# A change to a kernel

A Trainium2 kernel in raw Bass for eight cores. Each change is traced through the code before it is run; then its result is given, and at the end why.

## The inputs

From the reference program:

~~~python
D_MODEL = 1024
BATCH = 16
SEQ = 256
DEPTH = 2
DEC_BATCH = 8
DEC_SEQ = 2048
GRID_W = 64
CHUNK = 64
H_A = 4
DK_A = 128
DV_A = 128
D_A = H_A * DV_A
H_B = 4
DK_B = 128
DV_B = 128
D_B = H_B * DV_B
D_MIX = D_A + D_B
D_FF = 2816
ROPE_BASE = 10000.0
EPS = 1e-6
GATE_FLOOR = 1e-12
IN_SIZES = [H_A * DK_A, H_A * DK_A, H_A * DK_A, D_A, D_A, H_B * DK_B, H_B * DK_B, D_B, D_B]
IN_OFFSETS = [int(v) for v in np.cumsum(IN_SIZES)[:-1]]
D_IN = int(sum(IN_SIZES))
def setup_inputs(seed: int = 0) -> dict:
    key = jax.random.key(seed)
    ks = jax.random.split(key, 20)
    nrm = lambda k, shape, s: jax.random.normal(k, shape, jnp.float32) * s
    base_logit = jnp.log(2.0 ** (5.0 + jnp.arange(H_B, dtype=jnp.float32)) - 1.0)
    return {
        "x_prompt": nrm(ks[0], (BATCH, SEQ, D_MODEL), 1.0),
        "x_sample": nrm(ks[1], (DEC_BATCH, DEC_SEQ, D_MODEL), 1.0),
        "state_hgrn": nrm(ks[2], (DEC_BATCH, DEPTH, 2, H_A, DK_A, DV_A), 0.5),
        "state_ret": nrm(ks[3], (DEC_BATCH, DEPTH, 2, H_B, DK_B, DV_B), 0.5),
        "c": nrm(ks[4], (DEC_BATCH, D_MODEL), 1.0),
        "c_ctx": nrm(ks[5], (D_MODEL,), 1.0),
        "ada_w": nrm(ks[6], (DEPTH, D_MODEL, 6 * D_MODEL), 0.5 * D_MODEL ** -0.5),
        "ada_b": nrm(ks[7], (DEPTH, 6 * D_MODEL), 0.02),
        "norm_mix": 1.0 + nrm(ks[8], (DEPTH, D_MODEL), 0.05),
        "norm_ffn": 1.0 + nrm(ks[9], (DEPTH, D_MODEL), 0.05),
        "w_in": nrm(ks[10], (DEPTH, D_MODEL, D_IN), D_MODEL ** -0.5),
        "hgrn_lb_logits": nrm(ks[11], (DEPTH, 2, H_A * DK_A), 1.0),
        "hgrn_norm": 1.0 + nrm(ks[12], (DEPTH, D_A), 0.05),
        "ret_decay_logit": base_logit[None, None, :] + nrm(ks[13], (DEPTH, 2, H_B), 0.1),
        "ret_norm": 1.0 + nrm(ks[14], (DEPTH, D_B), 0.05),
        "w_out": nrm(ks[15], (DEPTH, D_MIX, D_MODEL), D_MIX ** -0.5),
        "w_up": nrm(ks[16], (DEPTH, D_MODEL, 2 * D_FF), D_MODEL ** -0.5),
        "w_down": nrm(ks[17], (DEPTH, D_FF, D_MODEL), D_FF ** -0.5),
        "norm_final": 1.0 + nrm(ks[18], (D_MODEL,), 0.05),
    }
~~~

## The kernel

This version passes the check below. Parts that the changes do not touch are left out, as marked.

~~~python
import numpy as np
from contextlib import ExitStack
import concourse.bass as bass
import concourse.mybir as mybir
from concourse.bass_utils import run_bass_kernel_spmd
F32 = mybir.dt.float32
BF16 = mybir.dt.bfloat16
AF = mybir.ActivationFunctionType
ALU = mybir.AluOpType
AX = mybir.AxisListType
NCORES = 8
L = 2
D = 1024
KC = 8
# ... lines 15 to 17 left out
TB = 512
NBLK = 5
T = TB * NBLK
SEQP = 256
SEQS = 2048
# ... lines 23 to 31 left out
P_HN = 168
P_RN = 176
P_RD = 184
NPAR = 200
C_M64 = 0
# ... lines 37 to 59 left out
ORDER1 = ((4, 3, 2, 1, 0), (0, 1, 2, 3, 4))
ORDER2 = ((0, 1, 2, 3, 4), (4, 3, 2, 1, 0))
# ... lines 62 to 64 left out
W_H = 0
W_R = 16384
W_HV = 28672
W_RV = 32768
# ... lines 69 to 71 left out
        self.engine = engine
        self.passed = {}
    def wait_ge(self, sem, value):
        if value > self.passed.get(sem.name, 0):
            self.engine.wait_ge(sem, value)
            self.passed[sem.name] = value
# ... lines 78 to 88 left out
def item(j):
    n, i = divmod(j, 5)
    return n % 2, n // 2, i
class Slot:
    def __init__(self, t):
        self.proj, self.gate, self.first, self.second, self.out = (self.at(t - k) for k in (0, 1, 2, 6, 7))
        self.copy, self.end = self.at(t - 3), self.at(t - 8)
# ... lines 96 to 102 left out
    return [(0, 16 + i) if i < 32 else (1, i - 32) for i in (2 * t, 2 * t + 1)]
def slot_groups(l, t):
    w = Slot(t)
    g = []
    if w.proj is not None:
        kind, h, i = item(w.proj)
        rope = ORDER1[l][i] > 0
        if kind == 0:
            g += [(("zf", l, w.proj), "A"), (("zb", l, w.proj), "A")]
        else:
# ... lines 113 to 129 stand in the diff
        g += [(("v0", l, w.gate), by), (("v1", l, w.gate), by)]
    if w.out is not None:
        g.append((("ss", l, w.out), "A"))
    for la, j in ada_of(l, t):
        g.append((("ada", la, j), "D"))
    return g
def layer_steps(l):
    steps = []
    for t in range(44):
        steps.append(("slot", t))
        if l == 1 and t == 0:
            steps.append(("last_norm", 0))
    steps += [("slot", 44), ("out", 0), ("slot", 45), ("norm2", 0), ("up", 0, 0, 11), ("slot", 46),
              ("up", 0, 11, NFF), ("slot", 47)]
    for i in range(NBLK):
        if i > 0:
            steps.append(("up", i, 0, NFF))
# ... lines 147 to 169 left out
    C = Counts()
# ... lines 171 to 294 left out
    kind, h, i = item(s)
    return (l * 4 + h) * 4 + len([b for b in ORDER1[l][:i] if b > 0])
def build_program():
# ... lines 298 to 318 left out
    C, FREE = count_events()
    LOADS = ring_loads()
    es = ExitStack()
    with es:
# ... lines 323 to 329 left out
        RH = sb("rh_s", [128, 30720], BF16)
        Qm = [RH[:, d * T:(d + 1) * T] for d in range(2)]
        Km = [RH[:, (2 + d) * T:(3 + d) * T] for d in range(2)]
        Vh = RH[:, 10240:15360].rearrange("p (c k) -> p c k", k=256)
        R1h = RH[:, 15360:20480].rearrange("p (c k) -> p c k", k=128)
        def rhf(off, n):
            return RH[:, off:off + 2 * n].bitcast(F32)
        SG = [rhf(20480 + d * 4096, TB) for d in range(2)]
        LN = [rhf(20480 + d * 4096 + 1024, TB) for d in range(2)]
        BB = [rhf(20480 + d * 4096 + 2048, TB) for d in range(2)]
# ... lines 340 to 347 stand in the diff
        qr, kr = RR[:, 0:T], RR[:, T:2 * T]
        Vr = RR[:, 5120:10240].rearrange("p (c k) -> p c k", k=256)
        R1r = RR[:, 10240:12800].rearrange("p (c k) -> p c k", k=128)
        rw = RR[:, 12800:14848].rearrange("p (t k c) -> p t k c", t=2, c=128)
        rvw = RR[:, 14848:16896].rearrange("p (k c) -> p k c", c=256)
        xbuf = [RH[:, 22528:30720].bitcast(F32).rearrange("p (k t) -> p k t", t=TB)]
        xbuf += [RR[:, 8192 * i:8192 * i + 8192].bitcast(F32).rearrange("p (k t) -> p k t", t=TB) for i in range(2)]
        hw = sb("hw_s", [128, 3, KC, 128], BF16)
        hvw = sb("hvw_s", [128, KC, 256], BF16)
        gw = [sb("gw%d_s" % k, [128, KC, 128], BF16) for k in range(2)]
        KT = {2: sb("kt2_s", [128, 4, 128], BF16), 3: sb("kt3_s", [128, 4, 128], BF16)}
        US = {2: sb("u2_s", [128, 9 * 128], F32), 3: sb("u3_s", [128, 9 * 128], F32)}
        U = {k: US[k][:, :].rearrange("p (c k) -> p c k", k=128) for k in US}
        gate = [US[2][:, 0:TB], US[2][:, TB:2 * TB]]
# ... lines 362 to 367 left out
        sqh = sb("sqh_s", [128, TB], BF16)
        rsh = sb("rsh_s", [128, TB], F32)
        sgg = sb("sgg_s", [128, TB], F32)
        och = sb("och_s", [128, TB], BF16)
        ro = sb("ro_s", [128, 4096], BF16)
        rope = [ro[:, 2048 * i:2048 * i + 2048].bitcast(F32).rearrange("p (a t) -> p a t", a=2) for i in range(2)]
        oc = ro[:, :].rearrange("p (k t) -> p k t", t=TB)
# ... lines 375 to 381 left out
        par = sb("par_s", [128, NPAR], F32)
        cst = sb("cst_s", [128, NCST], F32)
        ident = sb("ident_bf", [128, 128], BF16)
        rmat = sb("rmat_bf", [128, 128], BF16)
# ... lines 386 to 395 left out
        mA = sb("mid_s", [128, 2, 40], F32)
        eA = sb("end_s", [128, 2, 43], F32)
# ... lines 398 to 402 left out
        pO = ps("pO", [128, 512], F32)
# ... lines 404 to 418 left out
        def cs(c0, n=128):
            return cst[:, c0:c0 + n]
# ... lines 421 to 426 left out
        def rev(ap):
            return ap[:, ::-1]
        def c3(ap):
            return ap.rearrange("p (c t) -> p c t", t=64)
# ... lines 431 to 448 left out
        def epos(c):
            return c + 1 if c < 8 else c + 2
# ... lines 451 to 474 left out
        prev_o = before([k[1] for k in C.of if k[0] == "o"])
        hgrn_items = [(l, j) for l in range(L) for j in range(NITEM) if item(j)[0] == 0]
        ret_items = [(l, j) for l in range(L) for j in range(NITEM) if item(j)[0] == 1]
        prev_hgrn, prev_ret = before(hgrn_items), before(ret_items)
# ... lines 479 to 500 left out
        def tensor_program(pe):
            pw = Waiter(pe)
# ... lines 503 to 508 left out
            def wait_bank(key):
                a, d = FREE[key]
                pw.wait_ge(s["pj_act"], a)
                pw.wait_ge(s["pj_dve"], d)
                return bank(key)
            def project(w, src, key, nk=KC):
                po = wait_bank(key)
                for kc in range(nk):
                    i = pe.matmul(po[:, :], lhsT=w[:, kc, :], rhs=src[:, kc, :], start=(kc == 0), stop=(kc == nk - 1))
                i.then_inc(s["pj_full"], 1)
            def ada(l, j, w):
                po = wait_bank(("ada", l, j))
# ... lines 521 to 530 left out
            def values(l, j):
# ... lines 532 to 535 left out
                for half in range(2):
                    key = ("v%d" % half, l, j)
                    po = wait_bank(key)
# ... lines 539 to 544 left out
            def transposes(l, j, stage):
                kind, h, i = item(j)
                d, b = stage_of(l, j, stage)
                key = ("t%d" % stage, l, j)
                j1 = j if stage == 2 else s1_item(l, j)
                if kind == 0:
                    pw.wait_ge(s["Km"], C("Km", (l, j1, d)))
                else:
                    pw.wait_ge(s["kr"], C("kr", (l, j1)))
                src = Km[d] if kind == 0 else kr
                wait_bank(key)
                for c in range(4):
                    m = pe.transpose(bank16(key)[:, c, :], src[:, b * TB + c * 128:b * TB + (c + 1) * 128], ident[:, :])
                m.then_inc(s["pj_full"], 1)
            def state_sums(l, j, stage):
                kind, h, i = item(j)
                d, b = stage_of(l, j, stage)
                v = (Vh if kind == 0 else Vr)[:, b * 4:b * 4 + 4, (h % 2) * 128:(h % 2) * 128 + 128]
                pw.wait_ge(s["pj_act"], C("pj_act", ("t%d" % stage, l, j)))
                if kind == 1 and b > 0:
                    pw.wait_ge(s["pj_dve"], C("pj_dve", vkey(l, j, b, 1)))
                else:
                    pw.wait_ge(s["pj_act"], C("pj_act", vkey(l, j, b, 1)))
                if kind == 1 and b == 0:
                    v = Vp[:, :, (h % 2) * 128:(h % 2) * 128 + 128]
                if (l, j, stage) in prev_chain:
                    pw.wait_ge(s["ch"], C("ch", prev_chain[(l, j, stage)]))
                for c in range(n_chunks(kind)):
                    if kind == 0:
                        q, p0 = c // 2, 64 * (c % 2)
                        m = pe.matmul(pchunk(c), lhsT=KT[stage][p0:p0 + 64, q, :], rhs=v[p0:p0 + 64, q, :],
                                      start=True, stop=True)
                    else:
                        m = pe.matmul(pchunk(c), lhsT=KT[stage][:, c, :], rhs=v[:, c, :], start=True, stop=True)
                m.then_inc(s["p%d" % stage], 1)
            def scores(l, j):
# ... lines 581 to 583 left out
                if kind == 1:
                    pw.wait_ge(s["kr"], C("kr", (l, j1)))
                    pw.wait_ge(s["qr"], C("qr", (l, j1)))
                    po = wait_bank(("a", l, j))
# ... lines 588 to 597 left out
                for d in range(2):
                    for c in range(4):
# ... lines 600 to 605 left out
                        for g in range(2):
                            e0 = 64 * g + 32 - late
# ... lines 608 to 611 left out
            def outputs(l, j):
                kind, h, i = item(j)
                b = ORDER2[l][i]
                d1 = FIRST_DIR[l]
                v = (Vh if kind == 0 else Vr)[:, b * 4:b * 4 + 4, (h % 2) * 128:(h % 2) * 128 + 128]
                if (l, j) in prev_o:
                    pw.wait_ge(s["oc"], C("oc", prev_o[(l, j)]))
                if kind == 0:
                    pw.wait_ge(s["am"], C("am", (l, j, 1)))
                else:
                    pw.wait_ge(s["pj_dve"], C("pj_dve", ("a", l, j)))
                    pw.wait_ge(s["qd"], C("qd", (l, j, 1)))
                    pw.wait_ge(s["pj_dve"], C("pj_dve", vkey(l, j, b, 1)))
                pw.wait_ge(s["R2"], C("R2", (l, s1_item(l, j))))
                for c in range(4):
                    for d in range(2 if kind == 0 else 1):
                        pe.matmul(pO[:, c * 128:(c + 1) * 128], lhsT=v[:, c, :], rhs=Am[d][:, c, :],
                                  start=(c == 0 and d == 0), stop=False)
                n = n_chunks(kind)
                w = TB // n
                R1 = (R1h if kind == 0 else R1r)[:, b * n:(b + 1) * n, :]
                for stage, d in ((2, d1), (3, 1 - d1)):
                    if stage == 3:
                        pw.wait_ge(s["R3"], C("R3", (l, j)))
                    for c in range(n):
                        R = R1 if stage == 2 else R3
                        q = blk(Qm[d], b) if kind == 0 else Qd[d]
                        m = pe.matmul(pO[:, c * w:(c + 1) * w], lhsT=R[:, c if d == 0 else n - 1 - c, :],
                                      rhs=q[:, c * w:(c + 1) * w], start=False, stop=(stage == 3 and c == n - 1))
                m.then_inc(s["o"], 1)
            def slot(l, t):
                w = Slot(t)
                if w.proj is not None:
                    j = w.proj
                    kind, h, i = item(j)
                    b = ORDER1[l][i]
                    hb = hT[:, :, b * TB:(b + 1) * TB]
                    if t < 5:
                        pw.wait_ge(s["h"], C("h", (("n1", 0, i) if l == 0 else ("nn", 0, i), KC - 1)))
                    if kind == 0:
                        pw.wait_ge(hw_in, 16 * (l * 4 + h + 1))
                        project(hw[:, 1, :, :], hb, ("zf", l, j))
                        project(hw[:, 2, :, :], hb, ("zb", l, j))
                    else:
                        pw.wait_ge(rw_in, 16 * (l * 4 + h + 1))
                        project(rw[:, 0, :, :], hb, ("q", l, j))
# ... lines 658 to 692 stand in the diff
            pw.wait_ge(setup_dve, 11)
            pw.wait_ge(ada_first, 16)
            for j in range(16):
                ada(0, j, adf[:, j, :, :])
            for i in range(NBLK):
                for kc in range(KC):
                    square_sum(("n1", 0, i), kc)
            for l in range(L):
                for st in layer_steps(l):
                    if st[0] == "slot":
                        slot(l, st[1])
                    elif st[0] == "out":
                        i = st[1]
                        pw.wait_ge(oc_in, 16 * (l * NBLK + i + 1))
                        for f in range(KC):
                            if f % 2 == 0:
                                w = next_load()
                            project(w_tile(w, f % 2), oc, ("out", l, i, f))
# ... lines 711 to 715 left out
                    elif st[0] == "up":
                        i, j0, j1 = st[1:]
                        b = ORDER2[l][i]
                        pw.wait_ge(s["h"], C("h", (("n2", l, i), KC - 1)))
                        hb = hT[:, :, b * TB:(b + 1) * TB]
                        for j in range(j0, j1):
                            w = next_load()
                            project(w_tile(w, 0), hb, ("gate", l, i, j))
# ... lines 724 to 741 left out
        def scalar_program(ac):
# ... lines 743 to 749 left out
            def full(key):
                aw.wait_ge(s["pj_full"], C("pj_full", key))
                return bank(key)
# ... lines 753 to 795 left out
            def keys_out(l, j, stage):
                kind, h, i = item(j)
                d, b = stage_of(l, j, stage)
                key = ("t%d" % stage, l, j)
                full(key)
                if (l, j) in prev_p[stage]:
                    p = prev_p[stage][(l, j)]
                    aw.wait_ge(s["p%d" % stage], C("p%d" % stage, p))
                if stage == 2 and j == 0:
                    aw.wait_ge(s["nmm"], C("nmm", (("n1", 0, 4) if l == 0 else ("nn", 0, 4), KC - 1)))
                if kind == 1:
                    aw.wait_ge(tables, 32 * (l + 1))
                copy_out(key, KT[stage][:, :, :], bank16(key)[:, :, :],
                         None if kind == 0 else sm(O_KCOL + gcols(l, d, h)))
            def values_out(l, j):
# ... lines 811 to 815 left out
                for half in range(2):
                    dst = Vh[:, b * 4 + 2 * half:b * 4 + 2 * half + 2, :] if kind == 0 else Vp[:, 2 * half:2 * half + 2, :]
                    pv = full(("v%d" % half, l, j))
                    ac.activation(out=dst, in_=pv[:, :].rearrange("p (c k) -> p c k", k=256), func=AF.Copy).then_inc(s["pj_act"], 1)
            def stage_states(l, j, stage):
# ... lines 821 to 826 left out
                if kind == 0:
                    e = eA[:, d, 4:9:4] if d == 0 else eA[:, d, 5:0:-4]
                    aw.wait_ge(s["end"], C("end", (l, j if stage == 2 else s1_item(l, j), d)))
# ... lines 830 to 834 left out
                else:
                    mine(ac.activation(out=so[stage][:, 0, :], in_=fin[0], func=AF.Copy))
                    ac.activation(out=so[stage][:, 1, :], in_=fin[1], func=AF.Copy).then_inc(s["so%d" % stage], 1)
                after_mine()
            def slot(l, t):
                w = Slot(t)
                if w.proj is not None:
                    j = w.proj
                    kind, h, i = item(j)
                    b = ORDER1[l][i]
                    if l == 1 and t == 0:
                        aw.wait_ge(s["x_out0"], 32)
                    p = prev_hgrn.get((l, j))
                    if kind == 0:
                        for d, g in enumerate(("zf", "zb")):
                            pz = full((g, l, j))
                            if p is not None:
                                aw.wait_ge(s["k"], C("k", p + (d,)))
                            if t % 5 == 0:
# ... lines 854 to 869 stand in the diff
                        aw.wait_ge(s["Qm"], C("Qm", prev_hgrn[p] + (1,)))
# ... lines 871 to 880 stand in the diff
                    ac.activation(out=sgg[:, :], in_=pg[:, :], func=AF.Sigmoid).then_inc(s["pj_act"], 1)
                if w.proj is not None and kind == 0:
                    for d in range(2):
                        o_ = gcols(l, d, h)
                        aw.wait_ge(s["cl"], C("cl", (l, j, d)))
                        if p is not None:
# ... lines 887 to 892 stand in the diff
                        aw.wait_ge(s["dd"], C("dd", k + (d,)))
                        aw.wait_ge(masked, 12 * (l + 1))
                        if k in prev_hgrn:
                            aw.wait_ge(s["Qm"], C("Qm", prev_hgrn[k] + (d,)))
                        ac.activation(out=EP[d], in_=BB[d], func=AF.Exp).then_inc(s["ep"], 1)
                        aw.wait_ge(s["end"], C("end", k + (d,)))
                        aw.wait_ge(s["ep"], C("ep", k + (d,)))
                        ac.activation(out=BB[d], in_=BB[d], func=AF.Exp, scale=-1.0).then_inc(s["en"], 1)
                for stage in (2, 3):
                    jx = w.dec[stage]
# ... lines 903 to 910 stand in the diff
                        values_out(l, w.gate)
                if w.out is not None:
                    ps4 = full(("ss", l, w.out))
                    if p4 is not None:
                        aw.wait_ge(s["w"], C("w", p4))
                    ac.activation(out=rsh[:, :], in_=ps4[:, :], func=AF.Ln, bias=EPS, scale=1.0).then_inc(s["pj_act"], 1)
                    aw.wait_ge(s["pj_act"], C("pj_act", ("ss", l, w.out)))
                    ac.activation(out=rsh[:, :], in_=rsh[:, :], func=AF.Exp, scale=-0.5).then_inc(s["rs"], 1)
                for stage, jx in ((3, w.second), (2, w.first)):
                    if jx is not None and stage_of(l, jx, stage)[1] == 0:
# ... lines 921 to 923 left out
            def decay_tables(l):
                aw.wait_ge(tab_in, 16 * (l + 1))
                if l > 0:
                    aw.wait_ge(s["pj_dve"], C("pj_dve", ("a", l - 1, NITEM - 1)))
                    aw.wait_ge(s["qd"], C("qd", (l - 1, NITEM - 1, 1)))
                    aw.wait_ge(s["R3"], C("R3", (l - 1, NITEM - 1)))
                for h in range(H):
                    lf, lb = sm(O_LGAM + gcols(l, 0, h)), sm(O_LGAM + gcols(l, 1, h))
                    ac.activation(out=Dm[:, h, :], in_=tb(A_DP), func=AF.Exp, scale=lf, bias=LN_KSCALE).then_inc(tables, 1)
                    ac.activation(out=US[3][:, 512 + 128 * h:640 + 128 * h], in_=tb(A_DN), func=AF.Exp, scale=lb,
                                  bias=LN_KSCALE).then_inc(tables, 1)
                    ac.activation(out=gq[:, 0, h, :], in_=tb(A_TP1), func=AF.Exp, scale=lf).then_inc(tables, 1)
                    ac.activation(out=gq[:, 1, h, :], in_=rev(tb(A_TP1)), func=AF.Exp, scale=lb).then_inc(tables, 1)
# ... lines 937 to 943 left out
            ac.activation(out=sm(O_SC, 16), in_=par[:, P_COND:P_COND + 16], func=AF.Silu).then_inc(setup_act, 1)
            aw.wait_ge(setup_dve, 2)
            ac.activation(out=sm(O_LB + 8, 8), in_=sm(O_LB + 8, 8), func=AF.Sigmoid).then_inc(setup_act, 1)
# ... lines 947 to 959 left out
            for l in range(L):
                for st in layer_steps(l):
# ... lines 962 to 970 left out
                    elif st[0] == "up":
                        i, j0, j1 = st[1:]
                        for j in range(j0, j1):
# ... lines 974 to 977 left out
                            pg = full(("gate", l, i, j))
# ... lines 979 to 1001 left out
        def vector_program(ve):
# ... lines 1003 to 1009 left out
            def full(key):
                vw.wait_ge(s["pj_full"], C("pj_full", key))
                return bank(key)
# ... lines 1013 to 1045 left out
            def chain(l, j, stage):
# ... lines 1047 to 1090 left out
                if kind == 1 and prompt:
                    mine(ve.tensor_reduce(out=um[stage][:, :], in_=u[:, 0:4, :], axis=AX.X, op=ALU.add))
                    after_mine()
                    ve.tensor_scalar(out=um[stage][:, :], in0=um[stage][:, :], scalar1=1.0 / 128.0, scalar2=None,
                                     op0=ALU.mult).then_inc(s["um%d" % stage], 1)
            def centred_values(l, j):
# ... lines 1097 to 1104 left out
                for half in range(2):
                    key = ("v%d" % half, l, j)
                    pv = full(key).rearrange("p (c k) -> p c k", k=128)
                    if b == 0:
                        vw.wait_ge(s["pj_act"], C("pj_act", key))
                    if key in prev_v:
                        vw.wait_ge(s["pj_dve"], C("pj_dve", prev_v[key]))
# ... lines 1112 to 1114 left out
                    ve.scalar_tensor_tensor(out=dst.rearrange("p (c k) -> p c k", k=128),
                                            in0=vm[:, half, :].unsqueeze(2).to_broadcast([128, 4, 128]), scalar=-1.0 / 128.0,
                                            in1=pv, op0=ALU.mult, op1=ALU.add).then_inc(s["pj_dve"], 1)
            def decay_sums(l, j, stage):
                d, b = stage_of(l, j, stage)
                j1 = j if stage == 2 else s1_item(l, j)
                e0 = epos(8 * b)
                vw.wait_ge(s["mid"], C("mid", (l, j1, d)))
                vw.wait_ge(s["end"], C("end", (l, j1, d)))
                if d != FIRST_DIR[l]:
                    vw.wait_ge(s["end"], C("end", (l, j - j % 5 + 4, 1)))
                p = prev_hgrn.get(prev_hgrn.get((l, j)))
                if p is not None:
                    vw.wait_ge(s["ch"], C("ch", p + (stage,)))
                    vw.wait_ge(s["R%d" % stage], C("R%d" % stage, p))
                m = mA[:, d, 8 * b:8 * b + 8]
# ... lines 1131 to 1176 stand in the diff
                    b = ORDER1[l][i]
                    rope_now = kind == 1 and b > 0
                    if rope_now:
# ... lines 1180 to 1188 stand in the diff
                            ve.tensor_tensor(out=dst, in0=pb[:, :], in1=rb[:, 0, :], op=ALU.mult).then_inc(s["pj_dve"], 1)
                if w.proj is not None and kind == 0:
# ... lines 1191 to 1208 stand in the diff
                    o = head_outputs_before(l, jg)
                    if o is not None:
                        vw.wait_ge(s["o"], C("o", o))
                    vw.wait_ge(s["pj_dve"], C("pj_dve", ("q", l, jg)))
# ... lines 1213 to 1224 stand in the diff
                if po3 is not None:
                    vw.wait_ge(s["o"], C("o", po3))
                if kind3 == 0:
                    vw.wait_ge(s["at"], C("at", (l, j)))
                    for d in range(2):
                        ve.tensor_tensor(out=Am[d][:, :, :], in0=pA[d][:, :, :],
                                         in1=cs(C_HF if d == 0 else C_HB).unsqueeze(1).to_broadcast([128, 4, 128]),
                                         op=ALU.mult).then_inc(s["am"], 1)
                else:
                    pa = full(("a", l, j))
                    vw.wait_ge(masked, 12 * (l + 1))
                    ve.tensor_tensor(out=Am[0][:, :, :], in0=pa[:, :].rearrange("p (c t) -> p c t", t=128),
                                     in1=Dm[:, h3, :].unsqueeze(1).to_broadcast([128, 4, 128]),
                                     op=ALU.mult).then_inc(s["pj_dve"], 1)
            def residual(key, l, c, comp):
                i, f = key[2:]
                x = xbuf[x_buffer(l, i)][:, f, :]
                po = full(key)
                ve.scalar_tensor_tensor(out=x, in0=po[:, :], scalar=modcol(l, c, comp, f), in1=x, op0=ALU.mult,
                                        op1=ALU.add).then_inc(s["pj_dve"], 1)
            def decay_masks(l):
                vw.wait_ge(tables, 32 * (l + 1))
                for h in range(H):
                    t2 = US[3][:, 512 + 128 * h:640 + 128 * h]
                    ve.tensor_tensor(out=Dm[:, h, :], in0=Dm[:, h, :], in1=tb(A_TF), op=ALU.mult).then_inc(masked, 1)
                    ve.tensor_tensor(out=t2, in0=t2, in1=tb(A_TB), op=ALU.mult).then_inc(masked, 1)
                    vw.wait_ge(masked, 12 * l + 3 * h + 2)
                    ve.tensor_tensor(out=Dm[:, h, :], in0=Dm[:, h, :], in1=t2, op=ALU.add).then_inc(masked, 1)
# ... lines 1253 to 1257 left out
            ve.tensor_tensor(out=sm(O_LB + 8, 8), in0=par[:, P_LB + 8:P_LB + 16], in1=par[:, P_LB:P_LB + 8],
                             op=ALU.subtract).then_inc(setup_dve, 1)
# ... lines 1260 to 1331 left out
        def gpsimd_program(po):
# ... lines 1333 to 1338 left out
            def load_hgrn(l, h):
                src = win_d[l, :, W_H + h * 4096:W_H + h * 4096 + 3072]
                po.dma_start(out=hw[:, :, :, :], in_=src.rearrange("p (t k c) -> p t k c", t=3, c=128)).then_inc(hw_in, 16)
            def load_hgrn_values(l, m):
                src = win_d[l, :, W_HV + m * 2048:W_HV + m * 2048 + 2048]
                po.dma_start(out=hvw[:, :, :], in_=src.rearrange("p (k c) -> p k c", c=256)).then_inc(hvw_in, 16)
            def load_ret(l, h):
                src = win_d[l, :, W_R + h * 3072:W_R + h * 3072 + 2048]
                po.dma_start(out=rw, in_=src.rearrange("p (t k c) -> p t k c", t=2, c=128)).then_inc(rw_in, 16)
            def load_ret_values(l, m):
                src = win_d[l, :, W_RV + m * 2048:W_RV + m * 2048 + 2048]
                po.dma_start(out=rvw, in_=src.rearrange("p (k c) -> p k c", c=256)).then_inc(rvw_in, 16)
            def load_gate(l, kind, h):
                c0 = W_H + h * 4096 + 3072 if kind == 0 else W_R + h * 3072 + 2048
                src = win_d[l, :, c0:c0 + 1024].rearrange("p (k c) -> p k c", c=128)
                po.dma_start(out=gw[kind][:, :, :], in_=src).then_inc(gw_in[kind], 16)
            def slot_loads(l, t):
                h, r = divmod(t, 10)
                ln, hn = (l, h + 1) if h < 3 else (l + 1, 0)
# ... lines 1358 to 1393 left out
            def load_ada(l, t):
# ... lines 1395 to 1397 left out
                if t > 0:
                    gw_.wait_ge(s["pj_full"], C("pj_full", ("ada",) + ada_of(l, t - 1)[1]))
# ... lines 1400 to 1402 left out
                src = adaw_d[la, :, j:j + 2, :].rearrange("p t (k c) -> p t k c", c=128)
                po.dma_start(out=adr, in_=src).then_inc(ada_in, 16)
            def state_copies(l, j, stage):
# ... lines 1406 to 1416 left out
                else:
                    if (l, j) in prev_o:
                        gw_.wait_ge(s["o"], C("o", prev_o[(l, j)]))
                    dst = R3[:, 0:n, :]
                if kind == 0:
                    m = po.tensor_tensor(out=dst, in0=U[stage][:, 0:8, :],
                                         in1=dec(stage, j).unsqueeze(2).to_broadcast([128, 8, 128]), op=ALU.mult)
                elif b == 0:
                    gw_.wait_ge(s["um%d" % stage], C("um%d" % stage, (l, j)))
                    m = po.tensor_tensor(out=dst, in0=U[stage][:, 0:4, :],
                                         in1=um[stage][:, :].unsqueeze(2).to_broadcast([128, 4, 128]), op=ALU.subtract)
                else:
                    m = po.tensor_copy(out=dst, in_=U[stage][:, 0:4, :])
                m.then_inc(s["R%d" % stage], 1)
            def slot(l, t):
                w = Slot(t)
                slot_loads(l, t)
# ... lines 1434 to 1439 stand in the diff
                    if l == 1:
                        gw_.wait_ge(s["x_out1"], 32)
                    for g, x, y, tmp, dst in (("k", ak, bk, tk, kr), ("q", aq, bq, tq, qr)):
                        if b > 0:
                            gw_.wait_ge(s["pj_dve"], C("pj_dve", ("r" + g, l, jg)))
                            m = po.tensor_tensor(out=blk(dst, b), in0=x, in1=y, op=ALU.add)
                        else:
                            gw_.wait_ge(s["pj_act"], C("pj_act", (g, l, jg)))
                            m = po.tensor_copy(out=blk(dst, b), in_=tmp)
# ... lines 1449 to 1451 left out
                if w.proj is not None and item(w.proj)[0] == 0:
                    j = w.proj
                    h = item(j)[1]
                    for d in range(2):
                        gw_.wait_ge(s["pj_act"], C("pj_act", (("zf", "zb")[d], l, j)))
                        po.tensor_scalar(out=SG[d], in0=SG[d], scalar1=1.0, scalar2=sm(O_THR + gcols(l, d, h)), op0=ALU.min,
# ... lines 1458 to 1462 left out
                if w.gate is not None and item(w.gate)[0] == 0:
                    jg = w.gate
# ... lines 1465 to 1468 left out
                    for d in range(2):
                        gw_.wait_ge(s["k"], C("k", (l, jg, d)))
                        gw_.wait_ge(s["en"], C("en", (l, jg, d)))
                        po.tensor_tensor(out=blk(Km[d], b), in0=KK[d], in1=BB[d], op=ALU.mult).then_inc(s["Km"], 1)
                if w.proj is not None and item(w.proj)[0] == 0:
                    for d in range(2):
                        o_ = gcols(l, d, h)
                        gw_.wait_ge(s["ln"], C("ln", (l, j, d)))
# ... lines 1477 to 1518 left out
        def sync_program(sp):
            sw = Waiter(sp)
            issued = [0]
            def load():
# ... lines 1523 to 1530 left out
                if kind == "dn":
                    dst, src = slot_.rearrange("p (t k) -> p t k", k=1408), wdn_b[l, :, t0:t0 + 2, :]
                else:
                    w_b = {"out": wout_b, "up": wup_b}[kind]
                    dst = slot_[:, 0:n * 1024].rearrange("p (t k) -> p t k", k=1024)
                    src = w_b[l, :, t0:t0 + n, :]
# ... lines 1537 to 1551 left out
            def load_state(l, stage, n):
# ... lines 1553 to 1557 left out
                if c > 1:
                    lp, jp = [k[1] for k in C.of if k[0] == "s0_in%d" % stage][c - 2]
# ... lines 1560 to 1572 left out
            def load_x(l, i):
                n = x_buffer(l, i)
                if l < 0:
                    if i >= 2:
                        sw.wait_ge(s["nt"], C("nt", (("n1", 0, i - 2), KC - 1)))
                    b, src = ORDER1[0][i], xT_d
                else:
                    b, src = ORDER2[l][i], (xT_d if l == 0 else x_d)
# ... lines 1581 to 1677 left out
def _consts():
# ... lines 1679 to 1705 left out
    rope = np.zeros((128, 2, SEQS), np.float32)
    for dd in range(128):
        p = rows if dd < 64 else cols
        ang = (p * inv[dd % 32]).astype(np.float32)
        rope[dd, 0] = np.cos(ang)
        rope[dd, 1] = np.sin(ang)
# ... lines 1712 to 1722 left out
_CACHE = {}
def kernel(x_prompt, x_sample, state_hgrn, state_ret, c, c_ctx, ada_w, ada_b, norm_mix, norm_ffn, w_in,
# ... lines 1725 to 1733 left out
    cst, tabs, mats, rope = _CACHE["cst"]
# ... lines 1735 to 1745 left out
    for i in range(NCORES):
# ... lines 1747 to 1749 left out
        par = np.zeros((128, NPAR), np.float32)
# ... lines 1751 to 1792 left out
~~~

## The check

Each version is built for the chip and then run in the instruction-level simulator with its race detector on. The run must end, and the outputs must be finite and agree with the reference within bounds. A version can fail by a data race, a semaphore race, a deadlock, NaN or inf, wrong values, a read of memory that it has not written, or a refusal by the build. The simulator fills memory that was never written with NaN and refuses most reads of bytes that still belong to an earlier tile.

## Change 1, to the kernel above

~~~diff
--- before.py
+++ after.py
@@ -113,17 +113,16 @@
             g += [(("q", l, w.proj), "AD" if rope else "A"), (("k", l, w.proj), "AD" if rope else "A")]
     if w.second is not None:
         g.append((("t3", l, w.second), "A"))
-    if w.proj is not None:
-        if kind == 0:
-            g.append((("q", l, w.proj), "AD"))
-        elif rope:
-            g += [(("rk", l, w.proj), "D"), (("rq", l, w.proj), "D")]
+    if w.first is not None:
+        g.append((("t2", l, w.first), "A"))
+    if w.proj is not None and kind == 0:
+        g.append((("q", l, w.proj), "AD"))
     if w.out is not None:
         g.append((("g", l, w.out), "AD"))
+    if w.proj is not None and kind == 1 and rope:
+        g += [(("rk", l, w.proj), "D"), (("rq", l, w.proj), "D")]
     if w.second is not None and item(w.second)[0] == 1:
         g.append((("a", l, w.second), "D"))
-    if w.first is not None:
-        g.append((("t2", l, w.first), "A"))
     if w.gate is not None and item(w.gate)[1] % 2 == 0:
         kind, h, i = item(w.gate)
         by = "A" if kind == 0 else "D" if ORDER1[l][i] > 0 else "AD"
@@ -340,8 +339,8 @@
         EP = [rhf(20480 + d * 4096 + 3072, TB) for d in range(2)]
         QSB = [rhf(28672 + 1024 * i, TB) for i in range(2)]
         tab = rhf(22528, NTAB)
-        tq, tk = RH[:, 20480:20992], RH[:, 20992:21504]
-        aq, ak, bq, bk = SG[1], QSB[1], LN[0], LN[1]
+        ret_tmp = [(RH[:, 20480:20992], RH[:, 20992:21504], SG[1], QSB[1], LN[0], LN[1]),
+                   (RH[:, 28672:29184], RH[:, 29184:29696], BB[0], BB[1], EP[0], EP[1])]
         ring = RH[:, 0:NRING * RSLOT].rearrange("p (s k) -> p s k", k=RSLOT)
         act = RH[:, 11264:22528].rearrange("p (j t) -> p j t", t=TB)
         RR = sb("rr_s", [128, 16896], BF16)
@@ -658,35 +657,34 @@
                         project(rw[:, 1, :, :], hb, ("k", l, j))
                 if w.second is not None:
                     transposes(l, w.second, 3)
-                if w.proj is not None:
-                    if kind == 0:
-                        project(hw[:, 0, :, :], hb, ("q", l, j))
-                if w.out is not None:
-                    outputs(l, w.out)
-                if w.proj is not None and kind == 1 and b > 0:
-                    for g, src in (("k", tk), ("q", tq)):
-                            pw.wait_ge(s["pj_act"], C("pj_act", (g, l, j)))
-                            po = wait_bank(("r" + g, l, j))
-                            pe.matmul(po[:, :], lhsT=rmat[:, :], rhs=src, start=True, stop=True).then_inc(s["pj_full"], 1)
-                if w.second is not None:
-                    state_sums(l, w.second, 3)
+                if w.first is not None:
+                    transposes(l, w.first, 2)
+                if w.proj is not None and kind == 0:
+                    project(hw[:, 0, :, :], hb, ("q", l, j))
                 if w.out is not None:
                     k4, h4, i4 = item(w.out)
                     b4 = ORDER2[l][i4]
                     pw.wait_ge(gw_in[k4], 16 * (l * 4 + h4 + 1))
                     project(gw[k4], hT[:, :, b4 * TB:(b4 + 1) * TB], ("g", l, w.out))
+                    outputs(l, w.out)
+                if w.proj is not None and kind == 1 and b > 0:
+                    tq, tk = ret_tmp[i % 2][:2]
+                    for g, src in (("k", tk), ("q", tq)):
+                        pw.wait_ge(s["pj_act"], C("pj_act", (g, l, j)))
+                        po = wait_bank(("r" + g, l, j))
+                        pe.matmul(po[:, :], lhsT=rmat[:, :], rhs=src, start=True, stop=True).then_inc(s["pj_full"], 1)
+                if w.second is not None:
+                    state_sums(l, w.second, 3)
+                if w.first is not None:
+                    state_sums(l, w.first, 2)
                 if w.second is not None:
                     scores(l, w.second)
-                if w.first is not None:
-                    transposes(l, w.first, 2)
                 if w.gate is not None and item(w.gate)[1] % 2 == 0:
                     values(l, w.gate)
                 if w.out is not None:
                     pw.wait_ge(s["sqh"], C("sqh", (l, w.out)))
                     po = wait_bank(("ss", l, w.out))
                     pe.matmul(po[:, :], lhsT=ones128[:, :], rhs=sqh[:, :], start=True, stop=True).then_inc(s["pj_full"], 1)
-                if w.first is not None:
-                    state_sums(l, w.first, 2)
                 for n, (la, ja) in enumerate(ada_of(l, t)):
                     pw.wait_ge(ada_in, 16 * (t + 1))
                     ada(la, ja, adr[:, n, :, :])
@@ -854,16 +852,20 @@
                                 aw.wait_ge(s["qr"], s_before("qr", l, j))
                             ac.activation(out=SG[d], in_=pz[:, :], func=AF.Sigmoid).then_inc(s["pj_act"], 1)
                     else:
-                        if t % 5 == 0:
+                        tq, tk = ret_tmp[i % 2][:2]
+                        if i == 0:
                             aw.wait_ge(s["k"], C("k", (l, j - 1, 1)))
-                        elif ORDER1[l][i - 1] > 0:
-                            aw.wait_ge(s["pj_full"], C("pj_full", ("rq", l, j - 1)))
+                        elif i == 1:
+                            aw.wait_ge(s["Qm"], C("Qm", (l, j - 2, 1)))
+                            aw.wait_ge(s["Km"], C("Km", (l, j - 2, 1)))
                         else:
-                            aw.wait_ge(s["qr"], C("qr", (l, j - 1)))
+                            aw.wait_ge(s["qr"], C("qr", (l, j - 2)))
                         for g, tmp in (("q", tq), ("k", tk)):
                             copy_out((g, l, j), tmp)
                 if w.second is not None:
                     keys_out(l, w.second, 3)
+                if w.first is not None:
+                    keys_out(l, w.first, 2)
                 if w.proj is not None and kind == 0:
                     pq = full(("q", l, j))
                     if prev_hgrn.get(p) is not None:
@@ -871,10 +873,6 @@
                     ac.activation(out=QSB[j % 2], in_=pq[:, :], func=AF.Sigmoid).then_inc(s["pj_act"], 1)
                 if w.out is not None:
                     p4 = prev_o.get((l, w.out))
-                    aw.wait_ge(s["o"], C("o", (l, w.out)))
-                    if p4 is not None:
-                        aw.wait_ge(s["pj_full"], C("pj_full", ("ss",) + p4))
-                    ac.activation(out=sqh[:, :], in_=pO[:, :], func=AF.Square).then_inc(s["sqh"], 1)
                     pg = full(("g", l, w.out))
                     if p4 is not None:
                         aw.wait_ge(s["oc"], C("oc", p4))
@@ -887,6 +885,11 @@
                             aw.wait_ge(s["scan"], C("scan", p + (d,)))
                         ac.activation(out=LN[d], in_=SG[d], func=AF.Ln, scale=sm(O_OML + o_),
                                       bias=sm(O_LB + o_)).then_inc(s["ln"], 1)
+                if w.out is not None:
+                    aw.wait_ge(s["o"], C("o", (l, w.out)))
+                    if p4 is not None:
+                        aw.wait_ge(s["pj_full"], C("pj_full", ("ss",) + p4))
+                    ac.activation(out=sqh[:, :], in_=pO[:, :], func=AF.Square).then_inc(s["sqh"], 1)
                 if w.gate is not None and item(w.gate)[0] == 0:
                     k = (l, w.gate)
                     for d in range(2):
@@ -903,8 +906,6 @@
                     if jx is not None and item(jx)[0] == 0:
                         aw.wait_ge(s["ga%d" % stage], C("ga%d" % stage, (l, jx)))
                         ac.activation(out=dec(stage, jx), in_=dec(stage, jx), func=AF.Exp).then_inc(s["gx%d" % stage], 1)
-                if w.first is not None:
-                    keys_out(l, w.first, 2)
                 if w.gate is not None:
                     kv, hv, iv = item(w.gate)
                     if hv % 2 == 0 and (kv == 0 or ORDER1[l][iv] == 0):
@@ -1131,46 +1132,42 @@
                 e = eA[:, d, e0 - 1:e0 + 7] if d == 0 else eA[:, d, e0 + 1:e0 + 9]
                 ve.tensor_tensor(out=dec(stage, j), in0=m if d == 0 else rev(m), in1=e if d == 0 else rev(e),
                                  op=ALU.add).then_inc(s["ga%d" % stage], 1)
-            def gates(l, j):
+            def gates(l, j, d):
                 kind, h, i = item(j)
                 b = ORDER1[l][i]
-                for d in range(2):
-                    lnf, bb = (LN[d], BB[d]) if d == 0 else (rev(LN[d]), rev(BB[d]))
-                    k = (l, j, d)
-                    vw.wait_ge(s["ln"], C("ln", k))
-                    if (l, j) in prev_hgrn:
-                        vw.wait_ge(s["Km"], C("Km", prev_hgrn[(l, j)] + (d,)))
-                    ve.tensor_tensor_scan(out=bb, data0=cs(C_M64, 512), data1=lnf, initial=0.0, op0=ALU.mult,
-                                          op1=ALU.add).then_inc(s["scan"], 1)
-                    vw.wait_ge(s["scan"], C("scan", k))
-                    m = mA[:, d, 8 * b:8 * b + 8]
-                    ve.tensor_copy(out=m, in_=c3(BB[d])[:, :, 31 + d]).then_inc(s["mid"], 1)
-                    vw.wait_ge(s["mid"], C("mid", k))
-                    ve.tensor_tensor(out=c3(BB[d]), in0=c3(BB[d]), in1=m.unsqueeze(2).to_broadcast([128, 8, 64]),
-                                     op=ALU.subtract).then_inc(s["dd"], 1)
-                    vw.wait_ge(s["dd"], C("dd", k))
-                    e0 = epos(8 * b)
-                    lp, np_ = (l, j // 5 - 2) if j >= 10 else (l - 1, 6)
-                    if b == 0 and lp >= 0:
-                        vw.wait_ge(s["so2"], C("so2", (lp, 5 * np_ + ORDER1[lp].index(0))))
-                        vw.wait_ge(s["so3"], C("so3", (lp, 5 * np_ + ORDER2[lp].index(0))))
-                    ve.tensor_copy(out=eA[:, d, e0:e0 + 8], in_=c3(BB[d])[:, :, 63 - 63 * d]).then_inc(s["end"], 1)
+                lnf, bb = (LN[d], BB[d]) if d == 0 else (rev(LN[d]), rev(BB[d]))
+                k = (l, j, d)
+                vw.wait_ge(s["ln"], C("ln", k))
+                if (l, j) in prev_hgrn:
+                    vw.wait_ge(s["Km"], C("Km", prev_hgrn[(l, j)] + (d,)))
+                ve.tensor_tensor_scan(out=bb, data0=cs(C_M64, 512), data1=lnf, initial=0.0, op0=ALU.mult,
+                                      op1=ALU.add).then_inc(s["scan"], 1)
+                vw.wait_ge(s["scan"], C("scan", k))
+                m = mA[:, d, 8 * b:8 * b + 8]
+                ve.tensor_copy(out=m, in_=c3(BB[d])[:, :, 31 + d]).then_inc(s["mid"], 1)
+                vw.wait_ge(s["mid"], C("mid", k))
+                ve.tensor_tensor(out=c3(BB[d]), in0=c3(BB[d]), in1=m.unsqueeze(2).to_broadcast([128, 8, 64]),
+                                 op=ALU.subtract).then_inc(s["dd"], 1)
+                vw.wait_ge(s["dd"], C("dd", k))
+                e0 = epos(8 * b)
+                lp, np_ = (l, j // 5 - 2) if j >= 10 else (l - 1, 6)
+                if b == 0 and lp >= 0:
+                    vw.wait_ge(s["so2"], C("so2", (lp, 5 * np_ + ORDER1[lp].index(0))))
+                    vw.wait_ge(s["so3"], C("so3", (lp, 5 * np_ + ORDER2[lp].index(0))))
+                ve.tensor_copy(out=eA[:, d, e0:e0 + 8], in_=c3(BB[d])[:, :, 63 - 63 * d]).then_inc(s["end"], 1)
             def slot(l, t):
                 w = Slot(t)
-                if w.gate is not None and item(w.gate)[0] == 0:
-                    gates(l, w.gate)
+                hgrn_gate = w.gate is not None and item(w.gate)[0] == 0
+                if hgrn_gate:
+                    gates(l, w.gate, 0)
+                if w.end is not None:
+                    end(l, w.end)
+                if hgrn_gate:
+                    gates(l, w.gate, 1)
                 for stage in (2, 3):
                     jx = w.dec[stage]
                     if jx is not None and item(jx)[0] == 0:
                         decay_sums(l, jx, stage)
-                if w.end is not None:
-                    ke, he, ie = item(w.end)
-                    if (l, w.end) in prev_o:
-                        vw.wait_ge(s["oc_out"], 16 * C("oc_out", prev_o[(l, w.end)]))
-                    vw.wait_ge(s["w"], C("w", (l, w.end)))
-                    g0 = (P_HN if ke == 0 else P_RN) + l * 4 + he
-                    ve.scalar_tensor_tensor(out=och[:, :], in0=pO[:, :], scalar=par[:, g0:g0 + 1], in1=sgg[:, :],
-                                            op0=ALU.mult, op1=ALU.mult).then_inc(s["oc"], 1)
                 if w.proj is not None:
                     j = w.proj
                     kind, h, i = item(j)
@@ -1180,9 +1177,12 @@
                         rn = rope_number(l, j)
                         rb = rope[rn % 2]
                         vw.wait_ge(s["rope_in%d" % (rn % 2)], 16 * C("rope_in%d" % (rn % 2), (l, j)))
+                        aq, ak, bq, bk = ret_tmp[i % 2][2:]
                         n = kept.index((l, j))
-                        if n > 0:
-                            vw.wait_ge(s["qr"], n)
+                        if n > 1:
+                            vw.wait_ge(s["qr"], n - 1)
+                        if i == 1:
+                            vw.wait_ge(s["Km"], C("Km", (l, j - 2, 1)))
                         for g, dst in (("q", aq), ("k", ak)):
                             pb = full((g, l, j))
                             vw.wait_ge(s["pj_act"], C("pj_act", (g, l, j)))
@@ -1191,18 +1191,18 @@
                     pq = full(("q", l, j))
                     vw.wait_ge(s["pj_act"], C("pj_act", ("q", l, j)))
                     ve.tensor_tensor(out=QSB[j % 2], in0=pq[:, :], in1=QSB[j % 2], op=ALU.mult).then_inc(s["pj_dve"], 1)
-                elif w.proj is not None and rope_now:
+                if w.out is not None:
+                    pg = full(("g", l, w.out))
+                    vw.wait_ge(s["pj_act"], C("pj_act", ("g", l, w.out)))
+                    ve.tensor_tensor(out=sgg[:, :], in0=pg[:, :], in1=sgg[:, :], op=ALU.mult).then_inc(s["pj_dve"], 1)
+                if w.proj is not None and rope_now:
                     for g, dst in (("rk", bk), ("rq", bq)):
                         pb = full((g, l, j))
                         ve.tensor_tensor(out=dst, in0=pb[:, :], in1=rb[:, 1, :], op=ALU.mult).then_inc(s["pj_dve"], 1)
                 if w.second is not None:
                     chain(l, w.second, 3)
-                if w.out is not None:
-                    pg = full(("g", l, w.out))
-                    vw.wait_ge(s["pj_act"], C("pj_act", ("g", l, w.out)))
-                    ve.tensor_tensor(out=sgg[:, :], in0=pg[:, :], in1=sgg[:, :], op=ALU.mult).then_inc(s["pj_dve"], 1)
-                if w.second is not None:
-                    masks(l, w.second)
+                if w.first is not None:
+                    chain(l, w.first, 2)
                 if w.gate is not None and item(w.gate)[0] == 0:
                     jg = w.gate
                     bg = ORDER1[l][jg % 5]
@@ -1213,12 +1213,20 @@
                     for d in range(2):
                         vw.wait_ge(s["ep"], C("ep", (l, jg, d)))
                         ve.tensor_tensor(out=blk(Qm[d], bg), in0=QSB[jg % 2], in1=EP[d], op=ALU.mult).then_inc(s["Qm"], 1)
+                if w.second is not None:
+                    masks(l, w.second)
                 if w.gate is not None and item(w.gate)[0] == 1 and item(w.gate)[1] % 2 == 0:
                     centred_values(l, w.gate)
-                if w.first is not None:
-                    chain(l, w.first, 2)
                 for la, ja in ada_of(l, t):
                     ada(la, ja)
+            def end(l, j):
+                ke, he, ie = item(j)
+                if (l, j) in prev_o:
+                    vw.wait_ge(s["oc_out"], 16 * C("oc_out", prev_o[(l, j)]))
+                vw.wait_ge(s["w"], C("w", (l, j)))
+                g0 = (P_HN if ke == 0 else P_RN) + l * 4 + he
+                ve.scalar_tensor_tensor(out=och[:, :], in0=pO[:, :], scalar=par[:, g0:g0 + 1], in1=sgg[:, :],
+                                    op0=ALU.mult, op1=ALU.mult).then_inc(s["oc"], 1)
             def masks(l, j):
                 kind3, h3, i3 = item(j)
                 po3 = prev_o.get((l, j))
@@ -1434,6 +1442,7 @@
                 if w.gate is not None and item(w.gate)[0] == 1:
                     jg = w.gate
                     b = ORDER1[l][jg % 5]
+                    tq, tk, aq, ak, bq, bk = ret_tmp[jg % 5 % 2]
                     o = head_outputs_before(l, jg)
                     if o is not None:
                         gw_.wait_ge(s["o"], C("o", o))
~~~

### Trace

1. The hunks in order.
 - slot_groups: t2 moves to just after t3, and g moves before rk/rq. This sets the rotation of the shared PSUM banks and the pj_* counts.
 - Buffers: `tq..bk` become two sets in `ret_tmp`. The second is QSB[0] halves, BB[0], BB[1], EP[0], EP[1].
 - PE slot: transposes 2 and state_sums 2 move up, g precedes outputs, and rotations read `ret_tmp[i % 2]`.
 - ACT: new waits before the tq/tk copies. `keys_out(…, 2)` moves up, and the Square of pO moves after the LN activations.
 - DVE: gates are split by d with `end` between them. The qr wait is loosened, sgg precedes rk/rq, chain 2 comes up, and masks follow Qm.
 - Pool: unpacks `ret_tmp[jg % 5 % 2]`.

2. Do the pj_* counts still agree with the programs?
 - Group order is now zf,zb (or q,k); t3; t2; hgrn q; g; rk,rq; a; v0,v1; ss; ada.
 - PE fills projections, transposes 3, transposes 2, q, g, rk, rq, scores' a, values, ss, ada: the same order.
 - ACT increments pj_act for zf,zb or q,k, then t3, t2, q, g, v, ss. The Square increments `sqh` and LN increments `ln`, so their move shifts nothing.
 - DVE increments pj_dve for q,k; hgrn q; g; rk,rq; a (in masks); v; ada. All three agree.

3. Byte ranges, in RH columns.
 - Set 0: tq 20480–20992 and tk 20992–21504 (together SG[0]), SG[1] 24576–25600, QSB[1] 29696–30720, LN[0] 21504–22528, LN[1] 25600–26624.
 - Set 1: tq 28672–29184 and tk 29184–29696 (together QSB[0]), BB[0] 22528–23552, BB[1] 26624–27648, EP[0] 23552–24576, EP[1] 27648–28672.
 - The sets are disjoint, and the dtypes match the old uses: bf16 for tq/tk, fp32 for the rest. The Pool operands are all SBUF.

4. First ret head, layer 0: j=5 at slot 5, i=0, set 0. ACT waits `C("k", (l, j - 1, 1))`, the old wait, so SG is free. `ak` is QSB[1], last read by Qm of j=3 on the DVE itself. Item 4 uses QSB[0], and the last item of every hgrn head (4, 14, 24, 34) is even, so QSB[1] is not live.

5. j=6 at slot 6, i=1, set 1: is QSB[0] still needed by item 4? Item 4's Qm is formed in DVE slot 5, and ACT waits `C("Qm", (l, j - 2, 1))`, with j-2=4. BB is read last by Pool's Km multiply. Both ACT and DVE wait Km of (l,4,1), which follows `en` for d=1. Pool's FIFO, and `en` having been awaited, put the ACT reads before it as well. EP is read by Qm on the DVE, which waited `ep`. In layer 1, i=0 has no rope and i=1 is the first rope item. The `if i == 1` test fires there too.

6. j=7, 8, 9 wait `C("qr", (l, j - 2))`. qr(j-2) with rope follows pj_dve of rq, which follows the PE rotation, so tq, tk and all four products are dead. Without rope (layer 0 i=4, layer 1 i=0, both set 0) Pool itself reads tq and tk before qr.
 The DVE wait became `n - 1`. `kept` is not printed. Does the loosened count leave aq exposed? DVE first waits pj_act of (q,l,j), and ACT issued that copy only after qr(j-2), so the order holds for i≥2 whatever `kept` holds.

7. Return to hgrn, j=10, slot 10. ACT waits `s_before("qr", l, j)` before writing SG. The helper is not printed; the old layer 1 already needed j=9's SG[1] read covered by it. The same wait precedes ACT's writes of QSB[0] (j=10), LN, and EP one slot later. DVE's scan into BB waits `ln`, which ACT issues after it. Set 1's last user is j=8, earlier than j=9.

8. Overlays. xbuf[0] spans 22528–30720. Its reload waits are left out, but the old set already used SG[1], QSB[1] and LN[1] inside it for j=38 (layer 0) and j=39 (layer 1). The new set 1 is last read at qr of j=38, no later. `tab` also starts at 22528, and ACT's exponentials wait `masked`; the ret head comes after.

9. Does the split of gates deadlock?
 - `end` now stands between d=0 and d=1 and waits `w` of the item output one slot earlier.
 - Pool's Km for d=1 needs `en`, which needs dd of d=1, behind `end`.
 - A cycle needs `w` to be issued after this slot's Km on Pool. The line that raises `w` is left out.
 - Its inputs, `rs` and sgg, are complete in the preceding slot, so nothing printed forces that placement.

10. PE order and slots. Transposes 2 at slot t need Km or kr of item t-2, which Pool makes in slot t-1; that needs ACT's `en` of slot t-1 and nothing from slot t. state_sums 2 waits the preceding chain on pchunk, chain 3 of this slot. DVE reaches it after g and rk/rq, all of which PE issued before state_sums 3. KT[2] is guarded by the p2 wait in `keys_out`, which moved whole.

11. Bank waits: suppose only three shared banks.
 - Ret slot: q0, k1, t3:2, t2:0, g1, rk2, rq0, a1. t2 waits for DVE's aq product, which needs nothing later from PE; g waits for ak; rk waits for ACT's t3 copy; a waits for DVE's sgg, ahead of chain 3.
 - Hgrn slot: zf0, zb1, t3:2, t2:0, q1, g2. All are released by ACT in order.
 - No release depends on a later PE instruction.

12. chain 2 is now before Qm and masks. It needs p2, issued by PE before scores, and for hgrn gx2, which ACT reaches after the Square; the Square needs `o`, also earlier on PE. Qm waits `ep` and `o` of an output no later than this slot (gate 10 at slot 11, output 4). Chain's own waits on Pool copies are left out, so that piece stays open.

13. pO and sgg. outputs waits `oc`, raised by `end` earlier in the DVE slot. ACT overwrites sgg after `C("oc", p4)`. Square waits `o` and the earlier ss matmul. LN waits `cl`, which needs SG work on Pool. `p4` is set in the first out block, and `p` survives to the LN test.

14. Weighing. The riskiest new access is item i=1 writing QSB[0] and BB while the hgrn tail drains; the ACT waits on Qm and Km of (l, j-2, 1) and the DVE's own Km wait close it. What remains is a possible deadlock through unprinted Pool or chain placements (steps 9 and 12). Nothing printed forms a cycle or a race, so a pass is expected.

Verdict before the run: it passes the check (chance of passing: 79 in 100).

### Result

The version passed the check. It also gave the right result on a Trainium2 chip.

## Why change 1 passed

A near version failed with a data race:

~~~text
PsumBankConflict: PSUM bank conflict (core 0): PE WRITE(pj0) and the earlier DVE READ(pj0) both use PSUM bank 0, partitions 0-31, and nothing orders them: the earlier instruction is DVE instruction #247 and engine PE is only synchronized with DVE instructions through #246.
Prior Instruction I-22670 : DVE TensorTensor out=[dt.float32@sgg_s_set:[[512, 128], [1, 512]]] in=[dt.float32@pj0_set:[[512, 128], [1, 512]], dt.float32@sgg_s_set:[[512, 128], [1, 512]]] op=AluOpType.mult  update:S[s_pj_dve]++1
[cut]
~~~

From that version to this one (the hunks that bear on the fault; 5 others are left out):

~~~diff
--- before.py
+++ after.py
@@ -1186,5 +1192,9 @@
                     vw.wait_ge(s["pj_act"], C("pj_act", ("q", l, j)))
                     ve.tensor_tensor(out=QSB[j % 2], in0=pq[:, :], in1=QSB[j % 2], op=ALU.mult).then_inc(s["pj_dve"], 1)
-                elif w.proj is not None and rope_now:
+                if w.out is not None:
+                    pg = full(("g", l, w.out))
+                    vw.wait_ge(s["pj_act"], C("pj_act", ("g", l, w.out)))
+                    ve.tensor_tensor(out=sgg[:, :], in0=pg[:, :], in1=sgg[:, :], op=ALU.mult).then_inc(s["pj_dve"], 1)
+                if w.proj is not None and rope_now:
                     for g, dst in (("rk", bk), ("rq", bq)):
                         pb = full((g, l, j))
@@ -1192,8 +1202,4 @@
                 if w.second is not None:
                     chain(l, w.second, 3)
-                if w.out is not None:
-                    pg = full(("g", l, w.out))
-                    vw.wait_ge(s["pj_act"], C("pj_act", ("g", l, w.out)))
-                    ve.tensor_tensor(out=sgg[:, :], in0=pg[:, :], in1=sgg[:, :], op=ALU.mult).then_inc(s["pj_dve"], 1)
                 if w.first is not None:
                     chain(l, w.first, 2)
~~~

The easiest place to break is the `pj_dve` count that frees a shared PSUM bank. `wait_bank` waits for a count from `FREE`. The body of `count_events`, which makes it, is left out, but the counts evidently follow the `slot_groups` order, which now lists `g` before `rk` and `rq`. That holds only if DVE raises `pj_dve` in the same order, because a count does not say which instruction raised it.

The near version shows the alternative. Its DVE code ran `rk`, `rq`, then `chain(l, w.second, 3)`, then the `sgg` product. In a rope slot with an output, the first of the three increments came from `rk`, while the count reserved for `g` stood for it. PE could therefore reuse g's bank before `sgg` had been read from it. The message names that read, `out=[dt.float32@sgg_s_set`, in PSUM bank 0, with PE synchronised only through #246 and the read at #247. The PE write's key is not printed; it is likely one of the bank users after `rq`.

This version moves the `sgg` block ahead of `if w.proj is not None and rope_now:`, so the k-th increment is the k-th group. The rule comes from `wait_bank` and `slot_groups`. The Trainium skill's PSUM page adds that a TensorE write and a VectorE read of one bank and quadrant at once is a hardware error. The second temporary set is held by the ACT waits on `Qm` and `Km` of `j - 2` and by the `qr` waits.

The trace in hindsight. Step 2 decided it: it listed g, rk, rq for PE and DVE alike, exactly the agreement the near version lacked. Step 11 has a false phrase: "All are released by ACT in order"; `q` and `g` are "AD", so DVE must release them too. Among rope slots, the "a1" of its "Ret slot" occurs only at slots 15, 25 and 35 of layer 0, since `second` is t-6, and it does not end them: `ss` follows, after values at slot 25. The other rope slots go from `rq` to values and `ss`, where due.

The result settles the doubts about `w` (step 9) and chain 2 (step 12): no deadlock. Step 11's three banks were a supposition; steps 2, 6, 7, 8, 9, 10, 12 and 13 lean partly on unprinted lines.

To carry over. When bank releases are counted on one semaphore from a declared group order, and that order is changed, check that each engine's increments occur in the same order in every kind of slot, including rotary slots that also carry an output.
